# A change to a kernel

A Trainium2 kernel in Tile. Each change is traced through the code before it is run; then its result is given, and at the end why.

## The reference

~~~python
import math
import jax, jax.numpy as jnp
from jax import lax
import numpy as np
D_MODEL = 1024
BATCH = 1
SEQ = 512
DEPTH = 1
D_RNN = D_MODEL // 2
N_RNN_BLOCKS = 8
RNN_BLOCK = D_RNN // N_RNN_BLOCKS
CONV_WIDTH = 4
CONV_LEFT = 2
LRU_C = 8.0
N_ATTN_HEADS = 8
HEAD_DIM = 64
D_ATTN = N_ATTN_HEADS * HEAD_DIM
DILATED_PATTERNS = ((128, 1), (512, 4), (2048, 16))
Q_BLOCK = 128
N_BUCKETS = 32
MAX_DISTANCE = 1024
D_MIX = D_RNN + D_ATTN
D_IN = 2 * D_RNN + 3 * D_ATTN
D_FF = 4 * D_MODEL
EPS = 1e-6
NEG_INF = -1e30
kernel_name = "hybrid_rglru_dilated_attn_block"
def rms_norm(x, g):
    xf = x.astype(jnp.float32)
    y = xf * lax.rsqrt(jnp.mean(xf * xf, axis=-1, keepdims=True) + EPS)
    return (y * g.astype(jnp.float32)).astype(x.dtype)
def t5_bucket(rel):
    nb = N_BUCKETS // 2
    max_exact = nb // 2
    ret = jnp.where(rel > 0, nb, 0)
    n = jnp.abs(rel)
    nf = jnp.maximum(n, 1).astype(jnp.float32)
    large = max_exact + (jnp.log(nf / max_exact) / math.log(MAX_DISTANCE / max_exact)
                         * (nb - max_exact)).astype(jnp.int32)
    large = jnp.minimum(large, nb - 1)
    return ret + jnp.where(n < max_exact, n, large)
def centred_depthwise_conv(x, w, b):
    S = x.shape[1]
    xp = jnp.pad(x, ((0, 0), (CONV_LEFT, CONV_WIDTH - 1 - CONV_LEFT), (0, 0)))
    y = b
    for k in range(CONV_WIDTH):
        y = y + xp[:, k:k + S] * w[k]
    return y
def rg_lru(x, wa, ba, wx, bx, lam, reverse):
    B, S, _ = x.shape
    xb = x.reshape(B, S, N_RNN_BLOCKS, RNN_BLOCK)
    r = jax.nn.sigmoid((jnp.einsum('bsnc,ncd->bsnd', xb, wa).reshape(B, S, D_RNN) + ba).astype(jnp.float32))
    i = jax.nn.sigmoid((jnp.einsum('bsnc,ncd->bsnd', xb, wx).reshape(B, S, D_RNN) + bx).astype(jnp.float32))
    log_a = -LRU_C * jax.nn.softplus(-lam.astype(jnp.float32)) * r
    a = jnp.exp(log_a)
    b_in = jnp.sqrt(-jnp.expm1(2.0 * log_a)) * (i * x.astype(jnp.float32))
    def combine(c1, c2):
        a1, b1 = c1
        a2, b2 = c2
        return a1 * a2, a2 * b1 + b2
    _, h = lax.associative_scan(combine, (a, b_in), reverse=reverse, axis=1)
    return h
def dilated_attention(q, k, v, rel_bias):
    B, S, H, Dh = q.shape
    nb = S // Q_BLOCK
    scale = Dh ** -0.5
    pats = []
    for window, dil in DILATED_PATTERNS:
        half = window // (2 * dil)
        offs = jnp.arange(-half, half + 1, dtype=jnp.int32) * dil
        bias = rel_bias[t5_bucket(offs)].astype(jnp.float32).T
        pats.append((offs, bias))
    q_blocks = q.reshape(B, nb, Q_BLOCK, H, Dh).transpose(1, 0, 2, 3, 4)
    def one_block(args):
        qb, n = args
        pos = n * Q_BLOCK + jnp.arange(Q_BLOCK, dtype=jnp.int32)
        outs, lses = [], []
        for offs, bias in pats:
            kpos = pos[:, None] + offs[None, :]
            valid = (kpos >= 0) & (kpos < S)
            kidx = jnp.clip(kpos, 0, S - 1)
            kg = k[:, kidx]
            vg = v[:, kidx]
            logits = jnp.einsum('bqhd,bqjhd->bhqj', qb, kg).astype(jnp.float32) * scale
            logits = logits + bias[None, :, None, :]
            logits = jnp.where(valid[None, None], logits, NEG_INF)
            lse = jax.nn.logsumexp(logits, axis=-1)
            p = jnp.exp(logits - lse[..., None])
            outs.append(jnp.einsum('bhqj,bqjhd->bqhd', p.astype(v.dtype), vg).astype(jnp.float32))
            lses.append(lse)
        w = jax.nn.softmax(jnp.stack(lses, axis=0), axis=0)
        w = jnp.transpose(w, (0, 1, 3, 2))[..., None]
        o = jnp.sum(w * jnp.stack(outs, axis=0), axis=0)
        return o.astype(q.dtype)
    out = lax.map(one_block, (q_blocks, jnp.arange(nb, dtype=jnp.int32)))
    return out.transpose(1, 0, 2, 3, 4).reshape(B, S, H * Dh)
def setup_inputs(seed: int = 0) -> dict:
    key = jax.random.key(seed)
    ks = jax.random.split(key, 24)
    f32 = jnp.float32
    def nrm(k, shape, s):
        return jax.random.normal(k, shape, f32) * s
    def gain(k, shape):
        return 1.0 + 0.02 * jax.random.normal(k, shape, f32)
    def lam(k):
        u = jax.random.uniform(k, (DEPTH, D_RNN), f32, minval=0.9, maxval=0.999)
        s = u ** (1.0 / LRU_C)
        return jnp.log(s) - jnp.log1p(-s)
    return {
        "x": jax.random.normal(ks[0], (BATCH, SEQ, D_MODEL), f32),
        "attn_norm_g": gain(ks[1], (DEPTH, D_MODEL)),
        "w_in": nrm(ks[2], (DEPTH, D_MODEL, D_IN), D_MODEL ** -0.5),
        "conv_w": nrm(ks[3], (DEPTH, CONV_WIDTH, D_RNN), CONV_WIDTH ** -0.5),
        "conv_b": nrm(ks[4], (DEPTH, D_RNN), 0.01),
        "lru_wa_fwd": nrm(ks[5], (DEPTH, N_RNN_BLOCKS, RNN_BLOCK, RNN_BLOCK), RNN_BLOCK ** -0.5),
        "lru_ba_fwd": nrm(ks[6], (DEPTH, D_RNN), 0.01),
        "lru_wx_fwd": nrm(ks[7], (DEPTH, N_RNN_BLOCKS, RNN_BLOCK, RNN_BLOCK), RNN_BLOCK ** -0.5),
        "lru_bx_fwd": nrm(ks[8], (DEPTH, D_RNN), 0.01),
        "lru_lam_fwd": lam(ks[9]),
        "lru_wa_bwd": nrm(ks[10], (DEPTH, N_RNN_BLOCKS, RNN_BLOCK, RNN_BLOCK), RNN_BLOCK ** -0.5),
        "lru_ba_bwd": nrm(ks[11], (DEPTH, D_RNN), 0.01),
        "lru_wx_bwd": nrm(ks[12], (DEPTH, N_RNN_BLOCKS, RNN_BLOCK, RNN_BLOCK), RNN_BLOCK ** -0.5),
        "lru_bx_bwd": nrm(ks[13], (DEPTH, D_RNN), 0.01),
        "lru_lam_bwd": lam(ks[14]),
        "rel_bias": nrm(ks[15], (N_BUCKETS, N_ATTN_HEADS), 0.5),
        "norm_rnn_g": gain(ks[16], (DEPTH, D_RNN)),
        "norm_attn_g": gain(ks[17], (DEPTH, D_ATTN)),
        "w_out": nrm(ks[18], (DEPTH, D_MIX, D_MODEL), D_MIX ** -0.5),
        "mlp_norm_g": gain(ks[19], (DEPTH, D_MODEL)),
        "w_up": nrm(ks[20], (DEPTH, D_MODEL, D_FF), D_MODEL ** -0.5),
        "w_down": nrm(ks[21], (DEPTH, D_FF, D_MODEL), D_FF ** -0.5),
        "final_norm_g": gain(ks[22], (D_MODEL,)),
    }
def reference(x, attn_norm_g, w_in, conv_w, conv_b,
              lru_wa_fwd, lru_ba_fwd, lru_wx_fwd, lru_bx_fwd, lru_lam_fwd,
              lru_wa_bwd, lru_ba_bwd, lru_wx_bwd, lru_bx_bwd, lru_lam_bwd,
              rel_bias, norm_rnn_g, norm_attn_g, w_out,
              mlp_norm_g, w_up, w_down, final_norm_g):
    B, S, _ = x.shape
    for l in range(DEPTH):
        h = rms_norm(x, attn_norm_g[l])
        proj = h @ w_in[l]
        xr, gate, q, k, v = jnp.split(
            proj, [D_RNN, 2 * D_RNN, 2 * D_RNN + D_ATTN, 2 * D_RNN + 2 * D_ATTN], axis=-1)
        xr = centred_depthwise_conv(xr, conv_w[l], conv_b[l])
        h_f = rg_lru(xr, lru_wa_fwd[l], lru_ba_fwd[l], lru_wx_fwd[l], lru_bx_fwd[l], lru_lam_fwd[l], False)
        h_b = rg_lru(xr, lru_wa_bwd[l], lru_ba_bwd[l], lru_wx_bwd[l], lru_bx_bwd[l], lru_lam_bwd[l], True)
        y_rnn = (h_f + h_b).astype(x.dtype) * jax.nn.gelu(gate)
        qh = q.reshape(B, S, N_ATTN_HEADS, HEAD_DIM)
        kh = k.reshape(B, S, N_ATTN_HEADS, HEAD_DIM)
        vh = v.reshape(B, S, N_ATTN_HEADS, HEAD_DIM)
        y_attn = dilated_attention(qh, kh, vh, rel_bias)
        mix = jnp.concatenate([rms_norm(y_rnn, norm_rnn_g[l]), rms_norm(y_attn, norm_attn_g[l])], axis=-1)
        x = x + mix @ w_out[l]
        h = rms_norm(x, mlp_norm_g[l])
        x = x + jnp.square(jax.nn.relu(h @ w_up[l])) @ w_down[l]
    return rms_norm(x, final_norm_g)
_drawn_inputs = setup_inputs
def setup_inputs(seed=0):
    import zlib
    import numpy as np
    out = dict(_drawn_inputs(seed))
    spreads = {}
    factors = {'lru_ba_fwd': 41.056,
     'lru_bx_fwd': 31.713,
     'lru_ba_bwd': 41.651,
     'lru_bx_bwd': 30.773,
     'norm_rnn_g': 74.933,
     'norm_attn_g': 79.315,
     'mlp_norm_g': 14.172,
     'final_norm_g': 22.615}
    for name, (base, spread) in spreads.items():
        noise = np.random.default_rng([zlib.crc32(name.encode()), seed]).standard_normal(out[name].shape)
        drawn = base * np.exp(spread * noise) if base else spread * noise
        out[name] = __import__('jax').numpy.asarray(drawn.astype(out[name].dtype))
    for name, factor in factors.items():
        out[name] = (out[name] * factor).astype(out[name].dtype)
    return out
~~~

## The kernel

This version passes the check below.

~~~python
import math
from collections import deque
from contextlib import ExitStack
import numpy as np
import concourse.bass as bass
import concourse.tile as tile
from concourse import mybir
from concourse._compat import with_exitstack
from concourse.masks import make_identity
FT = mybir.dt.float32
FR = mybir.dt.float32r
AF = mybir.ActivationFunctionType
OP = mybir.AluOpType
P = 128
S = 512
D = 1024
KD = D // P
NH = 8
DH = 64
NBUCK = 32
MAXD = 1024
PATTERNS = ((128, 1), (512, 4), (2048, 16))
EPS = 1e-6
LRU_C = 8.0
NEG = -1e30
DFF = 4096
NF = DFF // P
PRE = 4
GA = 3
SC_V = (20, 22, 24, 26, 28, 30)
SC_G = (0, 2, 8, 10, 16, 18, 24, 26)
HF = NF // 2
VEC = {}
_o = 0
for _n, _w in (("ag", 8), ("w0", 4), ("w1", 4), ("w2", 4), ("w3", 4), ("cb", 4),
               ("ba0", 4), ("bx0", 4), ("ba1", 4), ("bx1", 4), ("lam", 8),
               ("yg", 8), ("mg", 8)):
    VEC[_n] = _o
    _o += _w
NVEC = _o
def bias_onehot():
    rel = np.arange(-(S - 1), S)
    m = np.zeros(rel.shape, np.int64)
    for window, dil in PATTERNS:
        half = window // (2 * dil)
        m += (rel % dil == 0) & (np.abs(rel) <= half * dil)
    nb = NBUCK // 2
    me = nb // 2
    n = np.abs(rel)
    nf = np.maximum(n, 1).astype(np.float32)
    large = me + (np.log(nf / np.float32(me)) / np.float32(math.log(MAXD / me))
                  * np.float32(nb - me)).astype(np.int32)
    large = np.minimum(large, nb - 1)
    bucket = np.where(rel > 0, nb, 0) + np.where(n < me, n, large)
    oh = np.zeros((NBUCK + 1, 2 * S), np.float32)
    oh[NBUCK, :] = NEG
    idx = np.arange(rel.size)
    keep = m > 0
    oh[bucket[keep], idx[keep]] = 1.0
    oh[NBUCK, idx[keep]] = np.log(m[keep].astype(np.float64)).astype(np.float32)
    return oh
@with_exitstack
def hybrid_kernel(ctx: ExitStack, tc, xw, xT, w_in, w_v, w_out, w_up, w_dn, gates, vecs, rel, onehot, fg, out):
    nc = tc.nc
    consts = ctx.enter_context(tc.tile_pool(name="consts", bufs=1))
    big = ctx.enter_context(tc.tile_pool(name="big", bufs=1))
    stream = ctx.enter_context(tc.tile_pool(name="stream", bufs=3))
    work = ctx.enter_context(tc.tile_pool(name="work", bufs=1))
    dram = ctx.enter_context(tc.tile_pool(name="dram", bufs=1, space=bass.MemoryType.DRAM))
    psum = ctx.enter_context(tc.tile_pool(name="psum", bufs=1, space=bass.MemoryType.PSUM))
    ctx.enter_context(tc.manual_schedule(engines={nc.tensor.engine, nc.scalar.engine, nc.vector.engine, nc.gpsimd.engine}))
    act = nc.scalar.activation
    stt = nc.vector.scalar_tensor_tensor
    NG = 49
    def g_(name, dt=FT, shape=(P, S)):
        return work.tile(list(shape), dt, name=name, tag="g", bufs=NG)
    def small(name, w):
        return work.tile([P, w], FT, name=name, tag="sm%d" % w, bufs=8)
    def ps_(name, tag):
        return psum.tile([P, S], FT, name=name, tag=tag, bufs={"pj": 4, "gs": 2, "et": 2}[tag])
    def f(t):
        return t.bitcast(FT)
    vt = consts.tile([P, NVEC], FT, name="vt")
    nc.scalar.dma_start(vt, vecs)
    def vec(n, i):
        return vt[:, VEC[n] + i:VEC[n] + i + 1]
    ones = consts.tile([P, P], FT, name="ones")
    nc.vector.memset(ones, 1.0)
    epsb = consts.tile([P, 1], FT, name="epsb")
    nc.vector.memset(epsb, EPS)
    ident = consts.tile([P, P], FT, name="ident")
    make_identity(nc, ident)
    mhalf = consts.tile([P, 4], FT, name="mhalf")
    nc.gpsimd.memset(mhalf, -0.5)
    warm = consts.tile([P, 1], FT, name="warm")
    act(warm, epsb, AF.Exp)
    pwarm = ps_("pwarm", "et")
    for _ in range(6):
        nc.tensor.matmul(pwarm[:, :P], lhsT=ones, rhs=ones, start=True, stop=True)
    def softplus_consts():
        ts, tt = nc.gpsimd.tensor_scalar, nc.gpsimd.tensor_tensor
        lam = vt[:, VEC["lam"]:VEC["lam"] + 8]
        e8, sp, z, z2, pl = [small(n, 8) for n in ("e8", "sp8", "z8", "z28", "pl8")]
        cneg = consts.tile([P, 8], FT, name="cneg")
        chalf = consts.tile([P, 8], FT, name="chalf")
        stt(e8, lam, -1.0, lam, op0=OP.mult, op1=OP.max)
        nc.vector.tensor_scalar(sp, lam, -1.0, 0.0, op0=OP.mult, op1=OP.max)
        yield
        act(e8, e8, AF.Exp, scale=-1.0)
        yield
        nc.vector.tensor_scalar(z, e8, 2.0, None, op0=OP.add)
        nc.vector.reciprocal(z, z)
        tt(z, z, e8, op=OP.mult)
        tt(z2, z, z, op=OP.mult)
        ts(pl, z2, 1.0 / 19, 1.0 / 17, op0=OP.mult, op1=OP.add)
        for c in (15, 13, 11, 9, 7, 5, 3, 1):
            if c == 7:
                yield
            tt(pl, pl, z2, op=OP.mult)
            ts(pl, pl, 1.0 / c, None, op0=OP.add)
        tt(pl, pl, z, op=OP.mult)
        ts(pl, pl, 2.0, None, op0=OP.mult)
        tt(sp, pl, sp, op=OP.add)
        ts(cneg, sp, -LRU_C, None, op0=OP.mult)
        ts(chalf, sp, 0.5 * LRU_C, None, op0=OP.mult)
        yield cneg, chalf
    spc = softplus_consts()
    next(spc)
    chunks = []
    chunks.extend([None] * 3)
    chunks.append(w_in[3])
    for kp in range(4):
        chunks.append(w_v[kp])
    for ct in range(4, 8):
        chunks.append(w_in[ct])
    for p in range(4):
        chunks.append(w_in[8 + p])
        chunks.append(w_in[12 + p])
    for h in range(2):
        for c in range(4):
            chunks.append(w_out[h, c])
    for h in range(2):
        for ff in range(HF):
            chunks.append(w_up[h * HF + ff])
        for n in range(2):
            for kk in range(HF // 2):
                chunks.append(w_dn[h, n, kk])
    C_V, C_G, C_QK, C_WO, C_UP = 4, 8, 12, 20, 28
    raws, splits = {}, {}
    st = {"rc": 0}
    def emit_dma(i):
        if i < len(chunks):
            r = stream.tile([P, 1024], FT, name="wraw", tag="wraw", bufs=3)
            nc.sync.dma_start(r, chunks[i])
            raws[i] = r
    def conv_hi(i):
        if i < len(chunks):
            hi = stream.tile([P, 1024], FR, name="whi", tag="whi", bufs=4)
            act(hi, raws[i], AF.Copy)
            splits[i] = (hi,)
    def conv_lo(i):
        if i < len(chunks):
            r = raws.pop(i)
            lo = stream.tile([P, 1024], FR, name="wlo", tag="wlo", bufs=4)
            nc.vector.tensor_tensor(lo, r, f(splits[i][0]), op=OP.subtract)
            splits[i] += (lo,)
        emit_dma(i + 3)
    def feed(c, k):
        if k == 2:
            conv_hi(c + 3)
        elif k == 4:
            conv_lo(c + 3)
    def mm3(o, a, b, first, last):
        nc.tensor.matmul(o, lhsT=a[0], rhs=b[0], start=first, stop=False)
        nc.tensor.matmul(o, lhsT=a[0], rhs=b[1], start=False, stop=False)
        nc.tensor.matmul(o, lhsT=a[1], rhs=b[0], start=False, stop=last)
    gwr = {}
    def gate_load(t):
        gwr[t] = g_("gwr")
        nc.sync.dma_start(gwr[t], gates[t])
    h_hi = big.tile([P, KD, S], FR, name="h_hi", tag="bigA")
    h_lo = big.tile([P, KD, S], FR, name="h_lo", tag="bigB")
    XW = S + 3 * P
    xwt, w3 = [], []
    for k in range(KD):
        if 4 <= k < 7:
            xwt.append(stream.tile([P, 1024], FT, name="wraw", tag="wraw", bufs=3)[:, :XW])
        else:
            xwt.append(work.tile([P, XW], FT, name="tw", tag="tw", bufs=4))
        if k == 0:
            nc.sync.dma_start(xwt[0][:, :S], xw[0][:, :S])
            nc.sync.dma_start(xwt[0][:, S:], xw[0][:, S:])
        else:
            nc.sync.dma_start(xwt[k], xw[k])
    sqx = {}
    def cvx(k):
        x, w = xwt[k][:, :S], xwt[k][:, S:]
        act(h_hi[:, k, :], x, AF.Copy, scale=vec("ag", k))
        hi, lo = g_("w3h", FR), g_("w3l", FR)
        act(hi[:, :3 * P], w, AF.Copy)
        stt(h_lo[:, k, :], x, vec("ag", k), f(h_hi)[:, k, :], op0=OP.mult, op1=OP.subtract)
        nc.vector.tensor_tensor(lo[:, :3 * P], w, f(hi)[:, :3 * P], op=OP.subtract)
        w3.append((hi, lo))
    def sq(k):
        sqx[k] = g_("sqx")
        act(sqx[k], xwt[k][:, :S], AF.Square)
    def addsq(k):
        nc.vector.tensor_tensor(sqx[0], sqx[0], sqx.pop(k), op=OP.add)
    cvx(0)
    next(spc)
    sq(0)
    next(spc)
    for k in range(1, KD):
        cvx(k)
        sq(k)
        if k >= 2:
            addsq(k - 1)
    emit_dma(3)
    for t in range(4):
        gate_load(t)
    emit_dma(4)
    addsq(7)
    emit_dma(5)
    def hk(k):
        return (h_hi[:, k, :], h_lo[:, k, :])
    def wk(c, k):
        if c < 3:
            return tuple(t[:, c * P:(c + 1) * P] for t in w3[k])
        hi, lo = splits[c]
        return (hi[:, k * P:(k + 1) * P], lo[:, k * P:(k + 1) * P])
    pxr = {t: ps_("pxr", "pj") for t in range(3)}
    for k in range(KD):
        for t in range(3):
            mm3(pxr[t], wk(t, k), hk(k), k == 0, k == KD - 1)
    def fan(t, c, n, w):
        base = t[:, c:c + 1]
        return bass.AP(tensor=base.tensor, offset=base.offset, ap=[base.ap[0]] + ([[1, n]] if n > 1 else []) + [[0, w]])
    def rows_of(cols, tag):
        pr = ps_("prow", tag)
        for tt in range(4):
            nc.tensor.transpose(pr[:, tt * P:(tt + 1) * P], cols(tt), ident)
        return pr
    def rstd_cols(ssc, n):
        v = small("rv", 4)
        nc.vector.tensor_scalar(v, ssc, 1.0 / n, EPS, op0=OP.mult, op1=OP.add)
        r = consts.tile([P, 4], FT, name="rcol_%d" % st["rc"])
        st["rc"] += 1
        nc.gpsimd.tensor_tensor(r, v, mhalf, op=OP.pow)
        return r
    def row_tile(cols, tag):
        pr = rows_of(lambda tt: fan(cols, tt, 1, P), tag)
        r = g_("rrow")
        act(r, pr, AF.Copy)
        return r
    def col_sums(ss, tag):
        pc = ps_("pcs", tag)
        for tt in range(4):
            nc.tensor.matmul(pc[:, tt:tt + 1], lhsT=ss[:, tt * P:(tt + 1) * P], rhs=ones[:, 0:1], start=True, stop=True)
        return pc[:, 0:4]
    ssx = sqx[0]
    relt = consts.tile([NBUCK + 1, NH], FT, name="relt")
    nc.scalar.dma_start(relt, rel)
    oht = [work.tile([NBUCK + 1, S], FT, name="oht", tag="g", bufs=NG) for _ in range(2)]
    for i in range(2):
        nc.scalar.dma_start(oht[i], onehot[:, i * S:(i + 1) * S])
    nbd = dram.tile([NH, 2 * S], FT, name="nbd")
    def bias_prep():
        for i in range(2):
            pbz = ps_("pbias", "pj")
            nc.tensor.matmul(pbz[0:NH, :], lhsT=relt, rhs=oht[i], start=True, stop=True)
            nbs = g_("nbs", shape=(NH, S))
            nc.vector.tensor_scalar(nbs, pbz[0:NH, :], -1.0, None, op0=OP.mult)
            nc.scalar.dma_start(nbd[:, i * S:(i + 1) * S], nbs)
    tws = {}
    def load_tw(h):
        t = work.tile([P, 896], FT, name="tw", tag="tw", bufs=4)
        ap = bass.AP(tensor=nbd.tensor, offset=nbd.offset + h * 2 * S, ap=[[1, P], [1, 896]])
        nc.sync.dma_start(t, ap)
        tws[h] = t
    xc, xch, xcl, gt = {}, {}, {}, {}
    gwt, gact = {}, {}
    def gate_weights(t):
        raw = gwr.pop(t)
        hi, lo = g_("gwh", FR), g_("gwl", FR)
        act(hi, raw, AF.Copy)
        nc.gpsimd.tensor_tensor(lo, raw, f(hi), op=OP.subtract)
        gwt[t] = (hi, lo)
    xrt = {}
    def conv_a(t, pp):
        xr = g_("xr")
        nc.vector.tensor_tensor(xr, pp, rstd, op=OP.mult)
        c = g_("xc")
        act(c, xr, AF.Identity, scale=vec("w2", t), bias=vec("cb", t))
        xrt[t], xc[t] = xr, c
    def conv_b(t):
        xr, c = xrt.pop(t), xc[t]
        stt(c[:, 2:], xr[:, :S - 2], vec("w0", t), c[:, 2:], op0=OP.mult, op1=OP.add)
        stt(c[:, 1:], xr[:, :S - 1], vec("w1", t), c[:, 1:], op0=OP.mult, op1=OP.add)
        stt(c[:, :S - 1], xr[:, 1:], vec("w3", t), c[:, :S - 1], op0=OP.mult, op1=OP.add)
    def conv_h(t):
        xch[t] = g_("xch", FR)
        act(xch[t], xc[t], AF.Copy)
    def conv_c(t):
        xcl[t] = g_("xcl", FR)
        nc.vector.tensor_tensor(xcl[t], xc[t], f(xch[t]), op=OP.subtract)
    def lru_gate(t, m):
        hi, lo = gwt[t]
        pg = ps_("pg", "pj")
        sl = slice(m * P, (m + 1) * P)
        mm3(pg, (hi[:, sl], lo[:, sl]), (xch[t], xcl[t]), True, True)
        o = g_("ga")
        act(o, pg, AF.Sigmoid, bias=vec(("ba0", "bx0", "ba1", "bx1")[m], t))
        gact[t, m] = o
    def lru_x(t):
        for m in (1, 3):
            o = gact[t, m]
            nc.vector.tensor_tensor(o, o, xc[t], op=OP.mult)
        del gwt[t], xc[t], xch[t], xcl[t]
    lru_a, lru_t = {}, {}
    def lru_exp(t):
        for d in range(2):
            r = gact[t, 2 * d]
            a = g_("la")
            act(a, r, AF.Exp, scale=cneg[:, d * 4 + t:d * 4 + t + 1])
            act(r, r, AF.Tanh, scale=chalf[:, d * 4 + t:d * 4 + t + 1])
            lru_a[t, d] = a
    def lru_sqrt(t):
        for d in range(2):
            act(gact[t, 2 * d], gact[t, 2 * d], AF.Sqrt)
    def lru_gelu(t):
        act(gt[t], gt[t], AF.Gelu_apprx_tanh)
    def scan_ops(t):
        hs = []
        def one(d):
            def pre():
                r, ix, a = gact[t, 2 * d], gact.pop((t, 2 * d + 1)), lru_a[t, d]
                stt(r, a, 1.0, r, op0=OP.add, op1=OP.mult)
                nc.vector.tensor_tensor(ix, ix, r, op=OP.mult)
                hs.append(ix)
            def run():
                r, ix, a = gact.pop((t, 2 * d)), hs.pop(), lru_a.pop((t, d))
                if d == 0:
                    nc.vector.tensor_tensor_scan(r, a, ix, 0.0, op0=OP.mult, op1=OP.add)
                else:
                    nc.vector.tensor_tensor_scan(r[:, ::-1], a[:, ::-1], ix[:, ::-1], 0.0, op0=OP.mult, op1=OP.add)
                hs.append(r)
            return [pre, run]
        ops = one(0)
        p1, r1 = one(1)
        def pre1():
            keep = hs.pop()
            p1()
            hs.append(keep)
            hs[0], hs[1] = hs[1], hs[0]
        def keep_hs():
            r1()
            scanned[t] = hs
        return ops + [pre1, keep_hs]
    scanned = {}
    def scan_ops_end(t):
        def both():
            hs, g = scanned.pop(t), gt.pop(t)
            nc.vector.tensor_tensor(hs[0], hs[0], hs[1], op=OP.add)
            nc.vector.tensor_tensor(g, g, hs[0], op=OP.mult)
            yrnn[t] = g
        return both
    ycat = {}
    ssy = {}
    pend = {}
    def y_sq(y, half):
        pend[half] = g_("ysq")
        act(pend[half], y, AF.Square)
    def y_add(half):
        q = pend.pop(half)
        if half in ssy:
            nc.vector.tensor_tensor(ssy[half], ssy[half], q, op=OP.add)
        else:
            ssy[half] = q
    def y_hi(k, y):
        ycat[k] = (g_("yh", FR), g_("yl", FR))
        act(ycat[k][0], y, AF.Copy, scale=vec("yg", k))
    def y_lo(k, y):
        hi, lo = ycat[k]
        stt(lo, y, vec("yg", k), f(hi), op0=OP.mult, op1=OP.subtract)
    yrnn = {}
    rr = {}
    rc = {}
    def rnn_cols():
        rc[0] = rstd_cols(col_sums(ssy[0], "et"), S)
    def rnn_rows():
        rr[0] = row_tile(rc[0], "et")
    def rnn_scaled(*ts):
        for t in ts:
            nc.vector.tensor_tensor(yrnn[t], yrnn[t], rr[0], op=OP.mult)
    def rnn_split(*ts):
        for t in ts:
            y_hi(t, yrnn[t])
        for t in ts:
            y_lo(t, yrnn.pop(t))
    def proj_thunks(c, tag, done):
        o = {}
        def mk(k):
            def run():
                if k == 0:
                    o["p"] = ps_("pp", tag)
                mm3(o["p"], wk(c, k), hk(k), k == 0, k == KD - 1)
                feed(c, k)
                if k == KD - 1:
                    done(o["p"])
            return run
        return [mk(k) for k in range(KD)]
    def gate_evac(t, p):
        g = g_("gt")
        nc.vector.tensor_tensor(g, p, rstd, op=OP.mult)
        gt[t] = g
    def weave(main, sub, first, step):
        for n, th in enumerate(main):
            th()
            if sub and n >= first and (n - first) % step == 0:
                sub.popleft()()
    pxr[3] = ps_("pxr", "pj")
    def xmm(ks):
        for k in ks:
            mm3(pxr[3], wk(3, k), hk(k), k == 0, k == KD - 1)
    conv_hi(3)
    conv_lo(3)
    gate_weights(0)
    rcol = rstd_cols(col_sums(ssx, "et"), D)
    conv_hi(4)
    gate_weights(1)
    cneg, chalf = next(spc)
    xmm((0, 1))
    xmm((2,))
    conv_lo(4)
    rstd = row_tile(rcol, "et")
    conv_a(0, pxr[0])
    conv_a(1, pxr[1])
    gate_weights(2)
    xmm((3, 4))
    conv_b(0)
    conv_h(0)
    conv_a(2, pxr[2])
    gate_weights(3)
    conv_hi(5)
    xmm((5, 6))
    conv_b(1)
    conv_h(1)
    conv_c(0)
    xmm((7,))
    conv_a(3, pxr[3])
    conv_c(1)
    pv = {}
    vtag = {0: "et", 2: "gs", 3: "gs", 1: "et"}
    steps = [(k, tt) for k in range(KD) for tt in (0, 2, 3, 1)]
    for n, (k, tt) in enumerate(steps):
        c = C_V + k // 2
        if k == 0:
            pv[tt] = ps_("pv", vtag[tt])
        hi, lo = splits[c]
        sl = slice((k % 2) * S, (k % 2 + 1) * S)
        tsl = slice(tt * P, (tt + 1) * P)
        mm3(pv[tt], (h_hi[:, k, tsl], h_lo[:, k, tsl]), (hi[:, sl], lo[:, sl]), k == 0, k == KD - 1)
        if n >= 16:
            feed(c, n % 8)
        if n in (8, 11, 14):
            conv_hi({8: 6, 11: 7, 14: 8}[n])
        if n in (9, 12, 15):
            conv_lo({9: 6, 12: 7, 15: 8}[n])
        if n >= GA and n < GA + 12 and (n - GA) % 3:
            t, m = (n - GA) // 3, 2 * ((n - GA) % 3 - 1)
            lru_gate(t, m)
            lru_gate(t, m + 1)
        if n == 0:
            conv_lo(5)
            conv_b(2)
        if n == 2:
            conv_b(3)
        if n == GA + 1:
            conv_h(2)
            conv_c(2)
        if n == GA + 2:
            conv_h(3)
            conv_c(3)
        if n - GA in (11, 12, 14, 15):
            lru_x({11: 0, 12: 1, 14: 2, 15: 3}[n - GA])
        if n - GA in (12, 13, 20, 22):
            lru_exp({12: 0, 13: 1, 20: 2, 22: 3}[n - GA])
        if n - GA in (16, 17, 27, 28):
            lru_sqrt({16: 0, 17: 1, 27: 2, 28: 3}[n - GA])
        if n == 18:
            bias_prep()
            load_tw(0)
            load_tw(1)
        if n == 19:
            scans = deque()
            for t in range(4):
                scans.extend(scan_ops(t)[:4])
        if n in SC_V:
            scans.popleft()()
    vs = big.tile([P, 4, S], FT, name="vs", tag="bigC")
    last = [scan_ops_end(t) for t in range(4)]
    def gate_done(t):
        def run(p):
            gate_evac(t, p)
        return run
    gsteps = [th for t in range(4) for th in proj_thunks(C_G + t, "pj", gate_done(t))]
    for n, th in enumerate(gsteps):
        th()
        if n in SC_G:
            scans.popleft()()
        if n in (7, 9, 15, 17):
            tt = {7: 0, 9: 2, 15: 3, 17: 1}[n]
            act(vs[:, tt, :], pv[tt], AF.Copy, scale=rcol[:, tt:tt + 1])
        if n >= 8 and n % 8 == 3:
            lru_gelu(n // 8 - 1)
    qs, ks = {}, {}
    def q_evac(p, pp):
        t = g_("qraw")
        stt(t[:, ::-1], pp, -(DH ** -0.5), rstd, op0=OP.mult, op1=OP.mult)
        qs[p] = t
    def k_evac(p, pp):
        t = g_("kraw")
        nc.vector.tensor_tensor(t, pp, rstd, op=OP.mult)
        ks[p] = t
    et, en, zs = {}, {}, {}
    psq = {}
    def att_s(p, qt):
        c0 = P * qt
        psq[p] = [ps_("ps", "gs") for _ in range(2)]
        for e in range(2):
            r = slice(64 * e, 64 * e + 64)
            nc.tensor.matmul(psq[p][e], lhsT=qs[p][r, c0:c0 + P], rhs=ks[p][r, :], start=True, stop=True)
    def att_e(p, qt):
        if qt == 0:
            en[2 * p], en[2 * p + 1] = [], []
            zs[p] = small("zz", 8)
        pss = psq.pop(p)
        c0 = P * qt
        for e in range(2):
            h = 2 * p + e
            t = g_("e")
            mn = small("mn", 1)
            nc.vector.tensor_tensor_reduce(t, pss[e], tws[h][:, c0:c0 + S], 1.0, 3.0e38, OP.add, OP.min, mn)
            act(t, t, AF.Exp, scale=-1.0, bias=mn, accum_out=zs[p][:, 2 * qt + e:2 * qt + e + 1])
            en[h].append(t)
        if qt == 3:
            del qs[p], ks[p], tws[2 * p], tws[2 * p + 1]
    def att_t(h, jt):
        pt = ps_("pt", "et")
        for qt in range(4):
            nc.tensor.transpose(pt[:, qt * P:(qt + 1) * P], en[h][qt][:, jt * P:(jt + 1) * P], ident)
        t = g_("ett")
        act(t, pt, AF.Copy)
        et[h, jt] = t
        if jt == 3:
            del en[h]
    pav, zrow, rzbs = {}, {}, {}
    def att_z(p):
        rz = small("rz", 8)
        nc.vector.reciprocal(rz, zs.pop(p))
        rzb = g_("rzb")
        nc.vector.tensor_copy(rzb, fan(rz, 0, 8, DH))
        rzbs[p] = rzb
    def att_r(p):
        rzb = rzbs.pop(p)
        pr = rows_of(lambda tt: rzb[:, tt * P:(tt + 1) * P], "et")
        zrow[p] = g_("zrow")
        act(zrow[p], pr, AF.Copy)
    def att_av(p, jts):
        if 0 in jts:
            pav[p] = ps_("pav", "pj")
        for jt in jts:
            for e in range(2):
                a = slice(64 * e, 64 * e + 64)
                h = 2 * p + e
                nc.tensor.matmul(pav[p][a, :], lhsT=vs[:, jt, h * DH:(h + 1) * DH], rhs=et.pop((h, jt)),
                                 start=jt == 0, stop=jt == 3)
        if 3 in jts:
            y = g_("yp")
            nc.vector.tensor_tensor(y[:, ::-1], pav.pop(p), zrow.pop(p), op=OP.mult)
            y_sq(y, 1)
            y_hi(4 + p, y)
            y_lo(4 + p, y)
            y_add(1)
    def q_thunks(p, is_k, tag="pj"):
        c = C_QK + 2 * p + is_k
        o = {}
        def mk(k):
            def run():
                if k == 0:
                    o["p"] = ps_("pqk", tag)
                mm3(o["p"], wk(c, k), hk(k), k == 0, k == KD - 1)
                feed(c, k)
                if k == KD - 1:
                    (k_evac if is_k else q_evac)(p, o["p"])
            return run
        return [mk(k) for k in range(KD)]
    x1 = {}
    def wok(c, j, k):
        hi, lo = splits[c]
        sl = slice((j * 4 + k) * P, (j * 4 + k + 1) * P)
        return hi[:, sl], lo[:, sl]
    def wo_thunks(half, c2):
        c = C_WO + half * 4 + c2
        o = {}
        def mk(j, k):
            def run():
                if k == 0:
                    o["p"] = ps_("pwo", "pj")
                mm3(o["p"], wok(c, j, k), ycat[half * 4 + k], k == 0, k == 3)
                feed(c, 4 * j + k)
                if k == 3:
                    cc = 2 * c2 + j
                    nc.vector.tensor_tensor(x1[cc], x1[cc], o["p"], op=OP.add)
            return run
        return [mk(j, k) for j in range(2) for k in range(4)]
    for n, th in enumerate(q_thunks(0, 0) + q_thunks(0, 1)):
        th()
        if n == 3:
            lru_gelu(3)
        if scans and n in (1, 5):
            scans.popleft()()
    fillers = deque()
    def fill(n):
        for _ in range(n):
            if fillers and fillers[0] is None:
                fillers.popleft()
                load_x()
            if fillers:
                fillers.popleft()()
    for p in range(1, 4):
        fillers.extend(q_thunks(p, 0) + q_thunks(p, 1))
    fillers.append(None)
    for c2 in range(4):
        fillers.extend(wo_thunks(0, c2))
    def load_x():
        xb = big.tile([P, KD, S], FT, name="x1", tag="bigA")
        for cc in range(KD):
            x1[cc] = xb[:, cc, :]
            nc.sync.dma_start(x1[cc], xT[cc])
    def rnn_end(t):
        last[t]()
    def rnn_sq(t):
        y_sq(yrnn[t], 0)
    fill(PRE)
    assert not scans
    early = {(0, 2): [lambda: rnn_sq(0)],
             (0, 3): [lambda: y_add(0), lambda: rnn_sq(1)],
             (1, 0): [lambda: y_add(0), lambda: rnn_sq(2)],
             (1, 1): [lambda: y_add(0), lambda: rnn_sq(3)],
             (1, 2): [lambda: y_add(0)]}
    late = {(0, 0): [lambda: rnn_end(0)], (0, 1): [lambda: rnn_end(1)],
            (0, 2): [lambda: rnn_end(2)], (0, 3): [lambda: rnn_end(3)],
            (1, 2): [rnn_cols], (1, 3): [rnn_rows, lambda: rnn_scaled(0, 1)],
            (2, 0): [lambda: rnn_split(0, 1), lambda: rnn_scaled(2, 3)],
            (2, 1): [lambda: rnn_split(2, 3)]}
    for i in range(5):
        for u in range(4):
            if i < 4:
                att_s(i, u)
                if u == 0 and i < 3:
                    load_tw(2 * i + 2)
                if u == 2 and i < 3:
                    load_tw(2 * i + 3)
            if i >= 1:
                att_t(2 * i - 2, u)
                att_t(2 * i - 1, u)
            if i < 4:
                att_e(i, u)
            if u == 2 and i >= 1:
                att_av(i - 1, (0, 1))
            if u == 0 and i >= 2:
                att_av(i - 2, (2, 3))
            if u == 0 and i >= 1:
                att_z(i - 1)
            for e in early.pop((i, u), ()):
                e()
            fill(2)
            if u == 1 and i >= 1:
                att_r(i - 1)
            fill(2)
            for e in late.pop((i, u), ()):
                e()
    fill(8)
    assert not fillers and not scans
    h2h = big.tile([P, KD, S], FR, name="h2h", tag="bigB")
    h2l = big.tile([P, KD, S], FR, name="h2l", tag="bigC")
    pw = {}
    tags = ["gs", "gs", "pj", "pj", "pj", "pj", "et", "et"]
    def wo_b(cc, k):
        c = C_WO + 4 + cc // 2
        if k == 0:
            pw[cc] = ps_("pwo", tags[cc])
        mm3(pw[cc], wok(c, cc % 2, k), ycat[4 + k], k == 0, k == 3)
    def wo_x(cc):
        t = g_("wot")
        nc.vector.tensor_tensor(t, pw[cc], rr[1], op=OP.mult)
        nc.vector.tensor_tensor(x1[cc], x1[cc], t, op=OP.add)
        act(h2h[:, cc, :], x1[cc], AF.Copy, scale=vec("mg", cc))
    def wo_l(cc):
        stt(h2l[:, cc, :], x1[cc], vec("mg", cc), f(h2h)[:, cc, :], op0=OP.mult, op1=OP.subtract)
    c = C_WO + 4
    wo_b(0, 0)
    wo_b(0, 1)
    conv_hi(c + 3)
    att_av(3, (2, 3))
    wo_b(0, 2)
    for k in range(3):
        wo_b(1, k)
    wo_b(2, 0)
    conv_lo(c + 3)
    cs = col_sums(ssy[1], "et")
    rc1 = rstd_cols(cs, S)
    wo_b(2, 1)
    wo_b(2, 2)
    wo_b(0, 3)
    wo_b(1, 3)
    rr[1] = row_tile(rc1, "et")
    conv_hi(c + 4)
    wo_b(2, 3)
    wo_x(0)
    wo_x(1)
    conv_lo(c + 4)
    wo_l(0)
    for k in range(4):
        wo_b(3, k)
    wo_x(2)
    wo_l(1)
    conv_hi(c + 5)
    wo_x(3)
    wo_l(2)
    for k in range(4):
        wo_b(4, k)
    conv_lo(c + 5)
    wo_x(4)
    wo_l(3)
    for k in range(4):
        wo_b(5, k)
    conv_hi(c + 6)
    wo_x(5)
    conv_lo(c + 6)
    wo_l(4)
    for k in range(4):
        wo_b(6, k)
    wo_x(6)
    wo_l(5)
    for k in range(4):
        wo_b(7, k)
    wo_x(7)
    wo_l(6)
    wo_l(7)
    fgt = [g_("fgt") for _ in range(2)]
    for n in range(2):
        nc.sync.dma_start(fgt[n], bass.AP(tensor=fg.tensor, offset=fg.offset + n * S, ap=[[0, P], [1, S]]))
    x1n, ssn = {}, {}
    for tt in range(4):
        for n in range(2):
            x1n[tt, n] = None
    r2 = {}
    def x1_transpose(tt, n):
        pt = ps_("pxt", "gs")
        for j in range(4):
            nc.tensor.transpose(pt[:, j * P:(j + 1) * P], x1[4 * n + j][:, tt * P:(tt + 1) * P], ident)
        t = g_("x1n")
        act(t, pt, AF.Copy)
        x1n[tt, n] = t
        s = small("ssn", 1)
        scr = g_("scr")
        act(scr, t, AF.Square, accum_out=s)
        ssn[tt, n] = s
        if n == 1:
            r = consts.tile([P, 1], FT, name="r2_%d" % tt)
            nc.vector.tensor_tensor(r, ssn[tt, 0], s, op=OP.add)
            nc.vector.tensor_scalar(r, r, 1.0 / D, EPS, op0=OP.mult, op1=OP.add)
            nc.vector.reciprocal(r, r)
            r2[tt] = r
    amat = {}
    def h2k(k):
        return (h2h[:, k, :], h2l[:, k, :])
    def up_evac(ff, p):
        r = g_("relu")
        act(r, p, AF.Relu)
        nc.vector.tensor_tensor(r, r, r, op=OP.mult)
        hi, lo = g_("ah", FR), g_("al", FR)
        act(hi, r, AF.Copy)
        nc.vector.tensor_tensor(lo, r, f(hi), op=OP.subtract)
        amat[ff] = (hi, lo)
    sso, xf = {}, {}
    def fin_half(tt, n):
        s = small("sso", 1)
        scr = g_("scr")
        act(scr, x1n[tt, n], AF.Square, accum_out=s)
        sso[tt, n] = s
    def fin(tt):
        r = small("rf", 1)
        nc.vector.tensor_tensor(r, sso[tt, 0], sso[tt, 1], op=OP.add)
        act(r, r, AF.Sqrt, scale=1.0 / D, bias=epsb)
        nc.vector.reciprocal(r, r)
        o = g_("ot")
        act(o, xf[tt], AF.Copy, scale=r)
        nc.scalar.dma_start(out[tt * P:(tt + 1) * P, 0:S], o)
        o = g_("ot")
        stt(o, x1n[tt, 1], r, fgt[1], op0=OP.mult, op1=OP.mult)
        nc.sync.dma_start(out[tt * P:(tt + 1) * P, S:], o)
    for half in range(2):
        c0 = C_UP + half * 32
        start = 0
        if half == 0:
            start = 3
            pu = [ps_("pu", "pj") for _ in range(start)]
            for k in range(KD):
                for i in range(start):
                    mm3(pu[i], wk(c0 + i, k), h2k(k), k == 0, k == KD - 1)
                    if i == 0:
                        feed(c0, k)
            conv_hi(c0 + 4)
            conv_lo(c0 + 4)
            for i in (0, 1):
                up_evac(i, pu[i])
            conv_hi(c0 + 5)
            conv_lo(c0 + 5)
            up_evac(2, pu[2])
        for ff in range(start, HF):
            p = ps_("pu", "pj")
            for k in range(KD):
                mm3(p, wk(c0 + ff, k), h2k(k), k == 0, k == KD - 1)
                feed(c0 + ff, k)
            up_evac(ff, p)
            if half == 0 and 4 <= ff < 12:
                x1_transpose((ff - 4) // 2, ff % 2)
        for n in range(2):
            dtag = ("gs", "gs", "et", "et") if n == 0 else ("pj",) * 4
            pd = [ps_("pd", dtag[tt]) for tt in range(4)]
            def dmm(kk, tt):
                hi, lo = splits[c0 + HF + n * 8 + kk // 2]
                sl = slice((kk % 2) * S, (kk % 2 + 1) * S)
                ts = slice(tt * P, (tt + 1) * P)
                ah, al = amat[kk]
                mm3(pd[tt], (ah[:, ts], al[:, ts]), (hi[:, sl], lo[:, sl]), kk == 0, kk == HF - 1)
            def devac(tt):
                stt(x1n[tt, n], pd[tt], r2[tt], x1n[tt, n], op0=OP.mult, op1=OP.add)
                if half == 1:
                    fin_half(tt, n)
                    if n == 0:
                        xf[tt] = g_("xf")
                        nc.vector.tensor_tensor(xf[tt], x1n[tt, 0], fgt[0], op=OP.mult)
                    else:
                        fin(tt)
            ntail = 8 if (half == 1 and n == 1) else 2
            for kk in range(HF - ntail):
                for tt in range(4):
                    dmm(kk, tt)
                    feed(c0 + HF + n * 8 + kk // 2, 4 * (kk % 2) + tt)
            if ntail == 8:
                conv_hi(len(chunks) - 1)
                conv_lo(len(chunks) - 1)
            for tt in range(4):
                for kk in range(HF - ntail, HF):
                    dmm(kk, tt)
                if ntail == 2:
                    feed(c0 + HF + n * 8 + 7, 2 * tt)
                devac(tt)
def kernel(**inputs):
    import concourse.bacc as _bacc
    import concourse.tile as _tile
    from concourse.bass_utils import run_bass_kernel_spmd as _run
    a = {n: np.asarray(v) for n, v in inputs.items()}
    cont = np.ascontiguousarray
    def cols(v):
        return v.reshape(-1, P).T
    arrs = {}
    wi = a["w_in"][0]
    xT = a["x"][0].T.reshape(KD, P, S)
    arrs["xw"] = cont(np.concatenate([xT, wi[:, :3 * P].reshape(KD, P, 3 * P)], axis=2))
    arrs["xT"] = cont(xT)
    arrs["w_in"] = cont(wi[:, :2048].reshape(KD, P, 16, P).transpose(2, 1, 0, 3).reshape(16, P, 1024))
    arrs["w_v"] = cont(wi[:, 2048:].reshape(4, 2, P, S).transpose(0, 2, 1, 3).reshape(4, P, 1024))
    arrs["w_out"] = cont(a["w_out"][0].reshape(2, 4, P, 4, 2, P).transpose(0, 3, 2, 4, 1, 5).reshape(2, 4, P, 1024))
    arrs["w_up"] = cont(a["w_up"][0].reshape(KD, P, NF, P).transpose(2, 1, 0, 3).reshape(NF, P, 1024))
    arrs["w_dn"] = cont(a["w_down"][0].reshape(2, 8, 2, P, 2, S).transpose(0, 4, 1, 3, 2, 5).reshape(2, 2, 8, P, 1024))
    g = np.zeros((4, P, 4, P), np.float32)
    for m, n in enumerate(("lru_wa_fwd", "lru_wx_fwd", "lru_wa_bwd", "lru_wx_bwd")):
        w = a[n][0].reshape(4, 2, DH, DH)
        for b in range(2):
            g[:, b * DH:(b + 1) * DH, m, b * DH:(b + 1) * DH] = w[:, b]
    arrs["gates"] = g.reshape(4, P, 4 * P)
    v = {"ag": a["attn_norm_g"][0], "cb": a["conv_b"][0],
         "ba0": a["lru_ba_fwd"][0], "bx0": a["lru_bx_fwd"][0],
         "ba1": a["lru_ba_bwd"][0], "bx1": a["lru_bx_bwd"][0],
         "lam": np.concatenate([a["lru_lam_fwd"][0], a["lru_lam_bwd"][0]]),
         "yg": np.concatenate([a["norm_rnn_g"][0], a["norm_attn_g"][0]]),
         "mg": a["mlp_norm_g"][0]}
    for k in range(4):
        v["w%d" % k] = a["conv_w"][0, k]
    arrs["vecs"] = cont(np.concatenate([cols(v[n]) for n in VEC], axis=1))
    arrs["rel"] = cont(np.concatenate([a["rel_bias"], np.ones((1, NH), np.float32)], axis=0))
    arrs["onehot"] = bias_onehot()
    arrs["fg"] = cont(a["final_norm_g"].reshape(1, D))
    nc = _bacc.Bacc("TRN2", target_bir_lowering=False, num_devices=1)
    feed, args = {}, []
    for n, arr in arrs.items():
        feed["in_%s_dram" % n] = arr
        args.append(nc.dram_tensor("in_%s_dram" % n, arr.shape, mybir.dt.from_np(arr.dtype),
                                   kind="ExternalInput").ap())
    args.append(nc.dram_tensor("out_0_dram", (S, D), FT, kind="ExternalOutput").ap())
    with _tile.TileContext(nc) as tc:
        hybrid_kernel(tc, *args)
    r = _run(nc, [feed], core_ids=[0])
    return r.results[0]["out_0_dram"].reshape(1, S, D)
~~~

## The check

Each version is built for the chip and then run in the instruction-level simulator with its race detector on. The run must end, and the outputs must be finite and agree with the reference within bounds. A version can fail by a data race, a semaphore race, a deadlock, NaN or inf, wrong values, a read of memory that it has not written, or a refusal by the build. The simulator fills memory that was never written with NaN and refuses most reads of bytes that still belong to an earlier tile. Tile gives a tile its slot at its first write; tiles of one tag take their slots in the order in which the code first writes them, while other ready work may be reordered; a deadlock over slots is found when the kernel is built.

## Change 1, to the kernel above

~~~diff
--- before.py
+++ after.py
@@ -26,9 +26,8 @@
 DFF = 4096
 NF = DFF // P
 PRE = 4
-GA = 3
-SC_V = (20, 22, 24, 26, 28, 30)
-SC_G = (0, 2, 8, 10, 16, 18, 24, 26)
+GA = 4
+SC = (24, 26, 28, 30, 32, 34, 40, 42, 48, 50, 56, 58)
 HF = NF // 2
 VEC = {}
 _o = 0
@@ -449,6 +448,19 @@
     xmm((7,))
     conv_a(3, pxr[3])
     conv_c(1)
+    scans = deque()
+    def lru_hooks(n):
+        m = n - GA
+        if m in (11, 12, 14, 15):
+            lru_x({11: 0, 12: 1, 14: 2, 15: 3}[m])
+        if m in (12, 13, 20, 22):
+            lru_exp({12: 0, 13: 1, 20: 2, 22: 3}[m])
+        if m in (16, 17, 27, 28):
+            t = {16: 0, 17: 1, 27: 2, 28: 3}[m]
+            lru_sqrt(t)
+            scans.extend(scan_ops(t)[:4])
+        if n in SC:
+            scans.popleft()()
     pv = {}
     vtag = {0: "et", 2: "gs", 3: "gs", 1: "et"}
     steps = [(k, tt) for k in range(KD) for tt in (0, 2, 3, 1)]
@@ -481,22 +493,11 @@
         if n == GA + 2:
             conv_h(3)
             conv_c(3)
-        if n - GA in (11, 12, 14, 15):
-            lru_x({11: 0, 12: 1, 14: 2, 15: 3}[n - GA])
-        if n - GA in (12, 13, 20, 22):
-            lru_exp({12: 0, 13: 1, 20: 2, 22: 3}[n - GA])
-        if n - GA in (16, 17, 27, 28):
-            lru_sqrt({16: 0, 17: 1, 27: 2, 28: 3}[n - GA])
+        lru_hooks(n)
         if n == 18:
             bias_prep()
             load_tw(0)
             load_tw(1)
-        if n == 19:
-            scans = deque()
-            for t in range(4):
-                scans.extend(scan_ops(t)[:4])
-        if n in SC_V:
-            scans.popleft()()
     vs = big.tile([P, 4, S], FT, name="vs", tag="bigC")
     last = [scan_ops_end(t) for t in range(4)]
     def gate_done(t):
@@ -506,8 +507,7 @@
     gsteps = [th for t in range(4) for th in proj_thunks(C_G + t, "pj", gate_done(t))]
     for n, th in enumerate(gsteps):
         th()
-        if n in SC_G:
-            scans.popleft()()
+        lru_hooks(32 + n)
         if n in (7, 9, 15, 17):
             tt = {7: 0, 9: 2, 15: 3, 17: 1}[n]
             act(vs[:, tt, :], pv[tt], AF.Copy, scale=rcol[:, tt:tt + 1])
@@ -618,7 +618,7 @@
         th()
         if n == 3:
             lru_gelu(3)
-        if scans and n in (1, 5):
+        if n in (1, 5):
             scans.popleft()()
     fillers = deque()
     def fill(n):
@@ -642,7 +642,10 @@
         last[t]()
     def rnn_sq(t):
         y_sq(yrnn[t], 0)
-    fill(PRE)
+    for n in range(PRE):
+        fill(1)
+        if n in (0, 2):
+            scans.popleft()()
     assert not scans
     early = {(0, 2): [lambda: rnn_sq(0)],
              (0, 3): [lambda: y_add(0), lambda: rnn_sq(1)],
~~~

### Trace

1. Hunks in order.
   - Constants: `GA` goes from 3 to 4. `SC_V` and `SC_G` go, and `SC` with 12 entries arrives.
   - Before the V loop: `scans = deque()` and a helper `lru_hooks(n)`, which calls `lru_x`, `lru_exp`, `lru_sqrt`, extends `scans` and pops. It touches tag "g" tiles (`ga`, `la`, `xc`).
   - V loop: the inline calls become `lru_hooks(n)`. The block at `n == 19` and the `SC_V` pop go.
   - Gate loop: `lru_hooks(32 + n)` replaces the `SC_G` pop.
   - First q/k loop: the guard `scans and` goes.
   - `fill(PRE)` becomes four `fill(1)` with pops at 0 and 2.
   - `GA` also moves `lru_gate` (PSUM tag "pj"), `conv_h` and `conv_c` for tiles 2 and 3.

2. Names. `SC_V` and `SC_G` were read only in the two removed lines. `lru_hooks` reads `GA`, `SC`, `scans`, `scan_ops`, `lru_x`, `lru_exp` and `lru_sqrt`, all defined above it. Its `m` and `t` are local, so the outer loop's `t, m = ...` is untouched. `fill` is defined above the new PRE loop. No name is missing.

3. Gate steps with GA = 4. The condition `n >= GA and n < GA + 12 and (n - GA) % 3` holds at n = 5, 6, 8, 9, 11, 12, 14, 15. They give t = 0, 0, 1, 1, 2, 2, 3, 3, with m = 0 and 2 alternating. `conv_h(2)`/`conv_c(2)` run at n = 5 and tile 3's at n = 6, while `conv_b(2)` and `conv_b(3)` run at n = 0 and 2. Gate t = 2 first reads `xch[2]` at n = 11, so each split is written before it is read. Tiles 0 and 1 have `conv_h` and `conv_c` before the loop.

4. Does `lru_x` meet its inputs? m = 11, 12, 14, 15 become n = 15, 16, 18, 19 for t = 0..3. It reads `gact[t, 1]` and `gact[t, 3]`. For t = 0 those were written at n = 5 and 6; for t = 3 at n = 14 and 15, four trips before n = 19. At n = 15 the gate code stands above `lru_hooks(n)`, and `del gwt[0]` there leaves the t = 3 entries alone. Inputs are present.

5. `lru_exp` comes at n = 16, 17, 24, 26 and `lru_sqrt` at n = 20, 21, 31, 32. The last falls outside the V loop's range 0..31. Is it lost? The gate loop calls `lru_hooks(32 + n)` with n = 0, so m = 28 and `lru_sqrt(3)` runs. V trips reach m = 27 and gate trips cover m = 28 to 59, so no key is met twice or skipped. Per t the order is exp, then sqrt, as needed. `cneg, chalf = next(spc)` stands before the loop.

6. Queue fill. Each sqrt appends the four closures of its t: t0 at 20, t1 at 21, t2 at 31, t3 at 32, total 16. Pops in `SC`:
   - 24, 26, 28, 30 take t0;
   - 32, 34, 40, 42 take t1;
   - 48, 50, 56, 58 take t2.
   
   At 32 the extend precedes the pop inside the helper; the head is t1's anyway. That is 12. The q/k loop pops at n = 1 and 5 (t3's first `pre` and `run`), and the PRE loop at n = 0 and 2 (`pre1`, `keep_hs`). The total is 16, so no popleft on an empty deque occurs and `assert not scans` holds.

7. Scan data. A `pre` reads r after `lru_sqrt(t)`, ix after `lru_x(t)` and `lru_a[t, d]` after `lru_exp(t)`. t0: 20 before 24. t1: 21 before 32. t2: 31 before 48. t3: 32 before q/k trip 1. The closures of one t still run in order without another t between them, so the `hs` swap in `pre1` sees the same lists. Values match the old schedule.

8. Consumers. `scan_ops_end(t)` pops `scanned[t]`, first at `late` (0, 0). `scanned[3]` is written by `keep_hs` in the PRE loop, before the attention loop begins. `gt[3]` is evacuated at gate trip 31 and `lru_gelu(3)` runs at q/k trip 3, unchanged. This closes on `rnn_end(3)` standing at (0, 3).

9. Slots of tag "g" (49). Scans finish two pops later, so `ix` and `la` live longer. Can the build deadlock? Taking last access as the end of life (the `pxr` and `pv` dicts keep PSUM tiles referenced while their tags are reused):
   - Entering V: oht 2, gate weights 8, rstd 1, xc 4, xr 2, xch/xcl 4 = 21.
   - n = 6: xr gone, two more split pairs, minus gate weights already spent; even ignoring every release, 23 plus 16 `ga` is 39.
   - n = 26: rstd 1, ga 16, la 8 = 25 at most, with short temporaries.
   - Gate loop adds gt 4 = 29; q and k add 2 = 31.
   
   The bound stays below 49 with no scan release counted at all. After PRE, rstd 1, r 8, gt 4, q/k 2 = 15 remain, the same set as before the change. The later, tighter part of the kernel therefore starts from an unchanged state.

10. PSUM "pj" (4 banks). `conv_a(3, pxr[3])` reads the last projection before the loop. The gates end at n = 15, each read by its Sigmoid; `bias_prep` takes banks at n = 18. A gate trip's two tiles wait only on evacuations earlier in program order. "et" and "gs" are not touched.

11. Weight streams. `conv_hi`/`conv_lo` trips 8, 9, 11, 12, 14, 15 and the `feed` calls do not depend on GA. Splitting `fill(4)` into `fill(1)` four times pops the same four fillers in order; the None marker lies far behind them. whi, wlo and wraw order stands.

12. Hazards. The moved work is ScalarE activations, VectorE ops and TensorE gate matmuls on the same operands, with no new operand kind. VectorE reading what VectorE just wrote needs a semaphore by the Trainium skill's Vector engine page; the kernel has none by hand, and Tile derives them from tile accesses, which these moves leave visible.

13. Weighing. The riskiest new access is t3's second scan, moved into the PRE loop, together with the longer life of its `la` and `ix`. `assert not scans`, met with a count of 16 pops for 16 closures, and the bound of 31 out of 49 slots close it. No fault was found, so the forecast is a pass.

Verdict before the run: it passes the check (chance of passing: 96 in 100).

### Result

The version passed the check. It also gave the right result on a Trainium2 chip.

## Why change 1 passed

A near version gave wrong values:

~~~text
output 0 (1, 512, 1024): relative error 5.786e-01 (under 2e-2 is asked for); farthest at (0, 182, 143): -7.624460697174072 for 56.48036193847656
~~~

From that version to this one:

~~~diff
--- before.py
+++ after.py
@@ -27,7 +27,6 @@
 NF = DFF // P
 PRE = 4
-GA = 5
-SC_V = (20, 22, 24, 26, 28, 30)
-SC_G = (0, 2, 8, 10, 16, 18, 24, 26)
+GA = 4
+SC = (24, 26, 28, 30, 32, 34, 40, 42, 48, 50, 56, 58)
 HF = NF // 2
 VEC = {}
@@ -450,4 +449,17 @@
     conv_a(3, pxr[3])
     conv_c(1)
+    scans = deque()
+    def lru_hooks(n):
+        m = n - GA
+        if m in (11, 12, 14, 15):
+            lru_x({11: 0, 12: 1, 14: 2, 15: 3}[m])
+        if m in (12, 13, 20, 22):
+            lru_exp({12: 0, 13: 1, 20: 2, 22: 3}[m])
+        if m in (16, 17, 27, 28):
+            t = {16: 0, 17: 1, 27: 2, 28: 3}[m]
+            lru_sqrt(t)
+            scans.extend(scan_ops(t)[:4])
+        if n in SC:
+            scans.popleft()()
     pv = {}
     vtag = {0: "et", 2: "gs", 3: "gs", 1: "et"}
@@ -482,20 +494,9 @@
             conv_h(3)
             conv_c(3)
-        if n - GA in (11, 12, 14, 15):
-            lru_x({11: 0, 12: 1, 14: 2, 15: 3}[n - GA])
-        if n - GA in (12, 13, 20, 22):
-            lru_exp({12: 0, 13: 1, 20: 2, 22: 3}[n - GA])
-        if n - GA in (16, 17, 27, 28):
-            lru_sqrt({16: 0, 17: 1, 27: 2, 28: 3}[n - GA])
+        lru_hooks(n)
         if n == 18:
             bias_prep()
             load_tw(0)
             load_tw(1)
-        if n == 19:
-            scans = deque()
-            for t in range(4):
-                scans.extend(scan_ops(t)[:4])
-        if n in SC_V:
-            scans.popleft()()
     vs = big.tile([P, 4, S], FT, name="vs", tag="bigC")
     last = [scan_ops_end(t) for t in range(4)]
@@ -507,6 +508,5 @@
     for n, th in enumerate(gsteps):
         th()
-        if n in SC_G:
-            scans.popleft()()
+        lru_hooks(32 + n)
         if n in (7, 9, 15, 17):
             tt = {7: 0, 9: 2, 15: 3, 17: 1}[n]
@@ -619,5 +619,5 @@
         if n == 3:
             lru_gelu(3)
-        if scans and n in (1, 5):
+        if n in (1, 5):
             scans.popleft()()
     fillers = deque()
@@ -643,5 +643,8 @@
     def rnn_sq(t):
         y_sq(yrnn[t], 0)
-    fill(PRE)
+    for n in range(PRE):
+        fill(1)
+        if n in (0, 2):
+            scans.popleft()()
     assert not scans
     early = {(0, 2): [lambda: rnn_sq(0)],
~~~

The rule comes from the code: `scan_ops(t)`'s `pre` multiplies r by (a + 1), and that equals sqrt(1 - a²) only if `lru_sqrt(t)` has already turned r's tanh into its root. The easiest break was t = 3. With `GA = 4`, m = 28 falls at n = 32, outside the V loop's 0 to 31. `lru_hooks(32 + n)` runs it at gate trip 0. `scans.extend(scan_ops(t)[:4])` stands after `lru_sqrt(t)`, so no scan can be queued before its root.

The near version has `GA = 5` with the hooks inside the V loop only. `lru_sqrt` is due at n = 21, 22, 32, 33, so the last two trips never come and t = 2 and t = 3 keep the bare tanh in both directions. Also `SC_V` pops t0's first `pre` at n = 20, one trip before `lru_sqrt(0)`. That forward input is built without the root, and the later root is overwritten by the scan. All inputs exist and stay finite, which fits the message: relative error 5.786e-01 and no NaN. How much each of these three losses contributes is not run.

The trace in hindsight. The forecast was right. Step 5 decided it: it placed `lru_sqrt(3)` at n = 32, outside 0..31, and closed it with `lru_hooks(32 + n)`. Step 6's count of 16 closures against 12 + 2 + 2 pops holds, and step 7 checks root before `pre` for every t.

Recounted: gates at n = 5, 6, 8, 9, 11, 12, 14, 15; exp at 16, 17, 24, 26; roots at 20, 21, 31, 32; the slot sums 21, 39, 25, 29, 31 and 15.

The result settles step 9's doubt over slots: the build found no deadlock, and the chip gave the right result.

To carry over. When a start offset such as `GA` delays work hooked to loop trips, recompute each hook's trip against the loop's last trip and against the queue pops that consume its result. Where the hook only changes an existing tile in place, as `lru_sqrt` does in the near version, a hook past the end is dropped silently and a pop before it reads an unfinished value.
